# A change to a kernel

A Trainium2 kernel in Tile. Each change is traced through the code before it is run; then its result is given, and at the end why.

## The inputs

From the reference program:

~~~python
D_MODEL = 1024
BATCH = 1
SEQ = 512
DEPTH = 2
CHUNK = 64
GDN_HEADS = 8
GDN_DK = 128
GDN_DV = 128
GDN_CONV = 4
GDN_QK = GDN_HEADS * GDN_DK
GDN_V = GDN_HEADS * GDN_DV
GDN_IN = 2 * GDN_QK + 2 * GDN_V + 2 * GDN_HEADS
GDN_DT_MIN = 1e-3
GDN_DT_MAX = 1e-1
S5_GROUP = 16
S5_GROUPS = D_MODEL // S5_GROUP
S5_STATE = 64
S5_DT_MIN = 1e-3
S5_DT_MAX = 1e-1
D_FF = 11 * D_MODEL // 4
N_EXPERTS = 8
TOP_K = 2
D_FF_EXPERT = D_FF // 2
N_EVEN = (DEPTH + 1) // 2
N_ODD = DEPTH // 2
ALPHA = (2 * DEPTH) ** 0.25
BETA_INIT = (8 * DEPTH) ** -0.25
LN_EPS = 1e-5
NORM_EPS = 1e-6
HEAD_DIM = 64
A_HEADS = 6
A_NOPE = 64
A_ROPE = 32
A_V = 64
Q_LORA = 768
KV_LORA = 256
ROPE_THETA = 10000.0
B_HEADS = 6
DILATED_PATTERNS = ((128, 1), (512, 4), (2048, 16))
C_HEADS = 4
IDX_HEADS = 8
IDX_DIM = 64
TOPK_MAX = 256
Q_BLOCK = 128
A_WIDTH = A_HEADS * A_V
B_WIDTH = B_HEADS * HEAD_DIM
C_WIDTH = C_HEADS * HEAD_DIM
MIX_WIDTH = A_WIDTH + B_WIDTH + C_WIDTH
N_ALIBI = B_HEADS + C_HEADS
def setup_inputs(seed=0):
    out = dict(first_inputs(seed))
    for name, value in second_inputs(seed + 1).items():
        if name != "x":
            out[name + "_2"] = value
    return out
def setup_inputs(seed=0):
    import zlib
    import numpy as np
    out = dict(_drawn_inputs(seed))
    spreads = {}
    factors = {'gdn_norm_g': 6.693,
     's5_lam_re': 8.0,
     's5_lam_im': 3.652,
     's5_log_dt': 3.563,
     's5_b_re': 4.418,
     's5_b_im': 4.339,
     's5_c_re': 4.316,
     's5_c_im': 4.614,
     'moe_b_router': 8.0,
     'b_ada_2': 6.07,
     'q_norm_g_2': 8.0,
     'kv_norm_g_2': 8.0,
     'w_uk_2': 2.756}
    for name, (base, spread) in spreads.items():
        noise = np.random.default_rng([zlib.crc32(name.encode()), seed]).standard_normal(out[name].shape)
        drawn = base * np.exp(spread * noise) if base else spread * noise
        out[name] = jnp.asarray(drawn.astype(out[name].dtype))
    for name, factor in factors.items():
        out[name] = (out[name] * factor).astype(out[name].dtype)
    return out
~~~

## The kernel

This version passes the check below. Parts that the changes do not touch are left out, as marked.

~~~python
import math
from contextlib import ExitStack, nullcontext
from itertools import islice
import numpy as np
import concourse.bass as bass
import concourse.tile as tile
from concourse import mybir
from concourse._compat import with_exitstack
FT = mybir.dt.float32
FR = mybir.dt.float32r
I32 = mybir.dt.int32
U8 = mybir.dt.uint8
AF = mybir.ActivationFunctionType
OP = mybir.AluOpType
# ... lines 15 to 17 left out
D = 1024
# ... lines 19 to 21 left out
NE = 8
# ... lines 23 to 28 left out
        self.tiles, self.kp = tiles, kp
# ... lines 30 to 34 left out
class Core:
# ... lines 36 to 44 left out
        self.ps = pool("ps", 1, space=PSUM)
# ... lines 46 to 52 left out
    def bank_at(self, i, name):
        return self.ps.tile([128, 512], FT, tag=f"b{i}", name=name, bufs=1)
    def hi(self, dst, src, **kw):
        return self.nc.scalar.activation(dst, src, AF.Copy, **kw)
    def lo(self, dst, src, hi, eng=None):
        return (eng or self.nc.vector).tensor_tensor(dst, src, hi.bitcast(FT), op=OP.subtract)
    def weights(self, src, k, n, dst=None, pin=False, eng=None, alone=False):
# ... lines 60 to 62 left out
    def split(self, r, k, n, dst=None, pin=False, eng=None, alone=False, fine=False):
# ... lines 64 to 70 left out
                h = self.wpool.tile([128, 1024], FR, tag="wh", name="wh")[:, :m]
                l = self.wpool.tile([128, 1024], FR, tag="wl", name="wl")[:, :m]
# ... lines 73 to 84 left out
        mm = self.nc.tensor.matmul
        mm(ps, wh, xh, start=start, stop=False)
        mm(ps, wh, xl, start=False, stop=False)
        return mm(ps, wl, xh, start=False, stop=stop)
    def mm3s(self, ps, ah, al, wh, wl, start, stop):
        mm = self.nc.tensor.matmul
        mm(ps, ah, wh, start=start, stop=False)
        mm(ps, ah, wl, start=False, stop=False)
        return mm(ps, al, wh, start=False, stop=stop)
# ... lines 94 to 116 left out
        self.ident, self.tri_incl, self.tri_strict, self.ones = (self.cst[:, i, :] for i in range(4))
# ... lines 118 to 161 left out
        self.rows[hf] = [self.bank_at(b, "lnab")[:, :256] for b in banks[1:]]
# ... lines 163 to 220 left out
    def norm(self, g, b, tmp, banks, apart=False, parts=True, each=None, eps=LN_EPS, mod=None):
        self.rows = {}
# ... lines 223 to 233 left out
        else:
            first = self.ln_apply(0, *args, iter(()), None)
# ... lines 236 to 245 left out
    def last_tiles(self, jobs, residual, norm):
        last = None
        for hf in range(2):
            c = slice(256 * hf, 256 * hf + 256)
            for m, p, n, w in jobs:
                late = hf and m == 7
                with self.tc.issue_after(last.ins) if last else nullcontext(), self.tc.issue_after(self.ln_row.ins) if late and len(jobs) > 2 else nullcontext():
                    for k in range(n):
                        wh, wl, xh, xl = w(k)
                        now = self.mm3(p[:, c], wh, wl, xh[:, c], xl[:, c], k == 0, k == n - 1)
                last = now
# ... lines 257 to 267 left out
    def gdn(self, dram):
        with ExitStack() as ctx:
            g1 = ctx.enter_context(self.tc.tile_pool(name="g1", bufs=1))
            g2 = ctx.enter_context(self.tc.tile_pool(name="g2", bufs=2))
            self._gdn(g1, g2, dram)
    def _gdn(self, g1, g2, dram):
        nc, tc, A = self.nc, self.tc, self.A
        mm = nc.tensor.matmul
        sm = self.small
        ident = self.ident
# ... lines 278 to 312 left out
        def project(h, w=None):
# ... lines 314 to 316 left out
            for j in range(3):
                p = self.bank("pp", "pp")
                wh, wl = (w1, w1, w2)[j]
# ... lines 320 to 405 left out
        def blocks(t):
            return bass.AP(tensor=t.tensor, offset=t.offset, ap=[[16 * 128 + 16, 64], [128, 16], [1, 16]])
        def invert():
# ... lines 409 to 422 left out
            D = [g1.tile([128, 8, 128], FT, tag=f"D{i}", name=f"D{i}") for i in (0, 1)]
# ... lines 424 to 568 left out
        for pair in range(4):
            o, D = ready[pair]
# ... lines 571 to 609 left out
    def ffn(self):
        nc, tc, A = self.nc, self.tc, self.A
        with ExitStack() as ctx:
            f1 = ctx.enter_context(tc.tile_pool(name="f1", bufs=1))
# ... lines 614 to 616 left out
            for hf in range(2):
                hh = f1.tile([128, 11, T], FR, tag="hh", name="hh")
                hl = f1.tile([128, 11, T], FR, tag="hl", name="hl")
# ... lines 620 to 629 left out
                for f in range(11):
                    if f in ahead:
                        ps = ahead[f]
                    else:
                        w = self.weights(A["w_13"][hf * 11 + f], 8, 256)
                        ps = []
# ... lines 636 to 705 left out
        v.tensor_tensor(y, y, e.bitcast(FT), op=OP.mult)
    def s5_prep(self, b1, b2):
        nc, tc, A = self.nc, self.tc, self.A
        v, g = nc.vector, nc.gpsimd
        mm = nc.tensor.matmul
# ... lines 711 to 747 left out
        for s in range(8):
            nc.scalar.activation(rv[:, :, :, s], ap[:, :, 7 - s], AF.Copy)
# ... lines 750 to 759 left out
        for B in range(4):
# ... lines 761 to 764 left out
            nc.scalar.activation(tab[:, 2], er[:, q, None].to_broadcast([128, 8, 64]), AF.Copy)
# ... lines 766 to 784 left out
        for hb in range(8):
            q = slice(4 * hb, 4 * hb + 4)
# ... lines 787 to 792 left out
            nc.scalar.activation(ca[:, 1], ca[:, 1], AF.Copy, scale=-1.0)
            nc.gpsimd.dma_start(self.s5_ca[hb], ca)
# ... lines 795 to 799 left out
            for i in range(2):
                p = self.bank("pt", "pgt")
                for j in range(4):
                    nc.tensor.transpose(p[:, j * 128:(j + 1) * 128], gg[:, i, j].rearrange("p s c -> p (s c)"),
                                        self.ident)
                nc.scalar.activation(gt[:, :, i], p.rearrange("p (j n) -> p j n", n=128), AF.Copy)
            nc.scalar.dma_start(self.s5_g[hb], gt)
            bd = b2.tile([128, 2, 4, 32], FT, tag="s5bd", name="s5bd")
            g.memset(bd, 0.0)
            for i in range(2):
                for m in range(2):
                    r_ = slice(64 * m, 64 * m + 64)
                    nc.scalar.activation(bd[r_, i, :, 16 * m:16 * m + 16], bb[r_, i, q], AF.Copy)
            p = self.bank("pt", "pk")
            for j in range(4):
                for i in range(2):
                    mm(p[32 * j:32 * j + 32, :128], bd[:, i, j], ca[:, i, j, 0:8].rearrange("p t c -> p (t c)"),
                       start=(i == 0), stop=(i == 1), tile_position=(0, 32 * j))
            kp = b2.tile([128, 256], FT, tag="s5kp", name="s5kp")
            g.memset(kp[:, :128], 0.0)
            nc.scalar.activation(kp[:, 128:], p[:, :128], AF.Copy)
            nc.scalar.dma_start(self.s5_k[hb], kp)
# ... lines 822 to 827 left out
    def s5(self):
        nc, tc, A = self.nc, self.tc, self.A
        v, g = nc.vector, nc.gpsimd
        mm = nc.tensor.matmul
        with ExitStack() as ctx:
# ... lines 833 to 837 left out
            ident = self.ident
# ... lines 839 to 854 left out
            def project(B):
                with tc.issue_after(self.ln_mark.ins) if B == 1 else nullcontext():
                    w = self.weights(A["w_s5"][B], 8, 256, eng=g if B < 2 else None)
# ... lines 858 to 861 left out
                for mp, (p, prod) in enumerate(jobs):
# ... lines 863 to 865 left out
                    nc.scalar.activation(u32[:, B, :, mp], p.rearrange("p (j s) -> p s j", s=8), AF.Copy)
            def front(B):
                Gt, Tab = load_in(B)
                un = b2.tile([128, 8, 8, 16], FT, tag="un", name="un", bufs=1)
                for hf in range(2):
                    p = self.bank("fr", "pun")
                    for s in range(4):
                        nc.tensor.transpose(p[:, s * 128:(s + 1) * 128],
                                            u32[:, B, 4 * hf + s].rearrange("p m j -> p (m j)"), ident)
                    nc.scalar.activation(un[:, :, 4 * hf:4 * hf + 4].rearrange("p q s c -> p s q c"),
                                         p.rearrange("p (s q c) -> p s q c", q=8, c=16), AF.Copy)
                U = b2.tile([128, 8, 2, 64], FT, tag="U", name="U")
                for hf in range(2):
                    p = self.bank("fr", "pU")
                    for q in range(4):
                        nc.tensor.transpose(p[:, q * 128:(q + 1) * 128], un[:, 4 * hf + q].rearrange("p s c -> p (s c)"), ident)
                    nc.vector.tensor_copy(U[:, 4 * hf:4 * hf + 4].rearrange("p q m j -> p (q m j)"), p)
                pS = [self.bank("fr", f"pS{i}") for i in range(2)]
                for q in range(8):
                    for i in range(2):
                        for m in range(2):
                            mm(pS[i][64 * m:64 * m + 64, 64 * q:64 * q + 64],
                               Gt[:, q // 4, q % 4, i, 64 * m:64 * m + 64], U[:, q, m],
                               start=True, stop=True, tile_position=(0, 64 * m))
# ... lines 890 to 902 left out
            def back(B, U, Hs):
                Yn = b2.tile([128, 8, 8, 16], FT, tag="Yn", name="Yn", bufs=1)
                for hf in range(2):
                    Tt, Ca = load_out(B, hf)
                    p = self.bank("bk", "pY")
                    for qq in range(4):
                        q = 4 * hf + qq
                        for m in range(2):
                            o = p[64 * m:64 * m + 64, 128 * qq:128 * qq + 128]
                            ks = slice(64 * m, 64 * m + 64)
                            mm(o, U[:, q, m], Tt[:, 2 * qq + m], start=True, stop=False,
                               tile_position=(0, 64 * m))
                            for i in range(2):
                                mm(o, Hs[i][ks, q, 0:64],
                                   Ca[ks, i, qq, 1:9].rearrange("p t c -> p (t c)"),
                                   start=False, stop=(i == 1), tile_position=(64 * m, 64 * m))
                    nc.scalar.activation(Yn[:, :, 4 * hf:4 * hf + 4].rearrange("p t q c -> p q t c"),
                                         p.rearrange("p (q t c) -> p q t c", t=8, c=16), AF.Copy)
                ps = []
                for hf in range(2):
                    p = self.bank("bk", "pYt")
                    for t in range(4):
                        nc.tensor.transpose(p[:, t * 128:(t + 1) * 128], Yn[:, 4 * hf + t].rearrange("p q c -> p (q c)"), ident)
                    ps.append(p.rearrange("p (t m j) -> p t m j", m=2, j=64))
                ys = []
                for m in range(2):
                    mt = 2 * B + m
                    y = b2.tile([128, 64, 8], FT, tag="y", name="y")
                    for hf in range(2):
                        ts_ = slice(4 * hf, 4 * hf + 4)
                        v.scalar_tensor_tensor(y[:, :, ts_].rearrange("p j t -> p t j"), u32[:, B, ts_, m],
                                               dsk[:, mt:mt + 1], ps[hf][:, :, m], op0=OP.mult, op1=OP.add)
# ... lines 935 to 951 left out
            for mt in range(8):
                hid = u32[:, mt // 2].rearrange("p s m j -> p (s m j)")[:, mt % 2 * T:(mt % 2 + 1) * T]
                self.hi(self.xh[:, mt, :], hid)
                self.lo(self.xl[:, mt, :], hid, self.xh[:, mt, :])
    def moe(self):
        with ExitStack() as ctx:
            m1 = ctx.enter_context(self.tc.tile_pool(name="m1", bufs=1))
            m2 = ctx.enter_context(self.tc.tile_pool(name="m2", bufs=2))
            self._glu(m1, m2)
            self._moe(m1, m2)
    def _glu(self, m1, m2):
        nc, tc, A = self.nc, self.tc, self.A
        v = nc.vector
        mm = nc.tensor.matmul
        pin = tc.keep_in_program_order
        gr = m2.tile([128, D], FT, tag="y", name="gr")[:6]
# ... lines 968 to 970 left out
        gh = m2.tile([128, D], FR, tag="y", name="gh")[:6]
        self.hi(gh, gr)
        self.lo(gr, gr, gh)
        v.tensor_scalar(gr, gr, mk[:, 1:2], None, op0=OP.mult)
        self.gb = m1.tile([128, D], FR, tag="gb", name="gb")[:6]
# ... lines 976 to 978 left out
        dgw = m1.tile([128, 8, 137], FT, tag="hTl1", name="dgw")
        for m in range(8):
            nc.gpsimd.tensor_scalar(dgw[:, m, 0:128], self.ident, lg[:, m:m + 1], None, op0=OP.mult)
# ... lines 982 to 992 left out
        rn = self.rn = m1.tile([128, 4, 8, 137], FT, tag="xg1", name="rn")
        acc = m1.tile([128, T], FT, tag="xg0", name="acc2")
        self.s2 = self.bank("pt", "s2")
        s2a = self.s2a = self.mc.tile([128, 4], FT, name="s2a")
        tmp = lambda n: m2.tile([128, T], FT, tag="xg", name=n)
        for m in range(8):
            w = self.weights(A["w_glu"][m], 8, 256)
            ps = []
            for j in range(2):
                p = self.bank("pp", "pglu")
                ms = slice(j * 128, (j + 1) * 128)
                with tc.issue_after(last.ins) if m > 1 else nullcontext():
                    for k in range(8):
                        now = self.mm3(p, w[0][:, k, ms], w[1][:, k, ms], self.xh[:, k], self.xl[:, k], k == 0, k == 7)
                ps.append(p)
            last = now
            s = tmp("sg")
            nc.scalar.activation(s, ps[1], AF.Sigmoid)
            v.tensor_tensor(s, s, ps[0], op=OP.mult)
# ... lines 1012 to 1024 left out
            for hf in range(2):
# ... lines 1026 to 1029 left out
                nc.scalar.activation(rn[:, 2 * hf:2 * hf + 2, m], p, AF.Copy)
            if 0 < m < 7:
                for j in range(2):
                    self.ada_sum(m1, 2 * m - 2 + j)
    def _moe(self, m1, m2):
        nc, tc, A = self.nc, self.tc, self.A
        v, g = nc.vector, nc.gpsimd
        mm = nc.tensor.matmul
        pin = tc.keep_in_program_order
        ident = self.ident
# ... lines 1040 to 1043 left out
        def unit(e, n):
            cc, u = divmod(n, 2)
            if n < 12:
                t, k, w = A["moe13"], 4, 512 if cc < 5 else 256
                o = cc * 512 * 1024 + u * 4 * w * 128
# ... lines 1049 to 1052 left out
        regs = {}
        def which(e):
            if e == 0:
                return slice(0, 1)
            if e not in regs:
                regs[e] = nc.values_load(order[0:1, e:e + 1], engines=(mybir.EngineType.SP,), min_val=1, max_val=NE - 1)
            return bass.ds(regs[e], 1)
        ring = [self.raw.tile([128, 2048], FT, tag="raw", name="ring") for _ in range(3)]
        class Stream:
            def __init__(st, units, place):
                st.units, st.place, st.taken = units, place, 0
# ... lines 1064 to 1066 left out
            def take(st, late=False, **kw):
                i = st.taken
                st.taken += 1
# ... lines 1070 to 1074 left out
        main = Stream([(e, n) for e in range(NE) for n in range(18)], 0)
        for i in range(3):
            main.load(i)
        pre = self.xp.tile([128, 2, 2048], FR, tag="xl", name="pre")
# ... lines 1079 to 1081 left out
        main.load(3)
        main.load(4)
        main.take(dst=pre, pin=True, eng=g, late=True)
# ... lines 1085 to 1088 left out
        pin(v.tensor_scalar(mu, L[:, :, 8], 1.0 / D, None, op0=OP.mult))
# ... lines 1090 to 1092 left out
        pin(v.scalar_tensor_tensor(va, va, 1.0 / D, rs, op0=OP.mult, op1=OP.subtract))
# ... lines 1094 to 1096 left out
        cols = mc.tile([128, 4, 3, 2], FR, name="ncol")
# ... lines 1098 to 1101 left out
        for i in range(4):
            nc.tensor.transpose(prow[:6, i * 128:(i + 1) * 128], cols[:, i].rearrange("p a b -> p (a b)").bitcast(FT),
                                ident)
        rows = m2.tile([128, T], FR, tag="xg", name="rows")[:6]
        nc.scalar.activation(rows, prow[:6], AF.Copy)
# ... lines 1107 to 1137 left out
        hot = m2.tile([128, 4, 256], FR, tag="xg", name="hot")
# ... lines 1139 to 1142 left out
        xn = self.xp.tile([128, 4, D], FT, tag="xh", name="xn")
        nh = [m1.tile([128, D], FR, tag=f"hT{t}", name="nh") for t in ("h0", "l0", "h1", "l1")]
        nl = m1.tile([128, 2, D], FR, tag="raw4", name="nl")
        nl = [nl[:, 0], nl[:, 1]] + [m2.tile([128, D], FR, tag="y", name="nl") for _ in range(2)]
        XG = [m1.tile([128, 2, 8, 2, 128], FR, tag="xg0", name="xg")]
# ... lines 1148 to 1150 left out
        for hf in range(2):
            c = slice(512 * hf, 512 * hf + 512)
            ps = []
            for i in range(4):
                p = self.bank("pc", "pxn")
                mm(p, ident, rn[:, i, 4 * hf:4 * hf + 4, 0:128], start=True, stop=False)
                mm(p, rows[:, i * 128:(i + 1) * 128], self.gb[:, c], start=False, stop=True)
                ps.append(p)
            for i in range(4):
                col = rs[:, i:i + 1]
                nc.scalar.activation(nh[i][:, c], ps[i], AF.Copy, scale=col)
                pin(v.scalar_tensor_tensor(nl[i][:, c], ps[i], col, nh[i][:, c].bitcast(FT), op0=OP.mult, op1=OP.subtract))
                g.tensor_tensor(xn[:, i, c], nh[i][:, c].bitcast(FT), nl[i][:, c].bitcast(FT), op=OP.add)
                for k in range(4):
                    kk = 4 * hf + k
                    o = O[kk // 2][:, kk % 2 * 256:kk % 2 * 256 + 256]
                    ks = slice(kk * 128, kk * 128 + 128)
                    mm(o, nh[i][:, ks], hot[:, i], start=False, stop=False)
                    mm(o, nl[i][:, ks], hot[:, i], start=False, stop=(i == 3 and k % 2 == 1))
            for j in range(2 * hf, 2 * hf + 2):
                th, tl = (XG[0][:, a, 2 * j:2 * j + 2].rearrange("p k b n -> p (k b n)") for a in range(2))
                self.hi(th, O[j])
                pin(self.lo(tl, O[j], th))
        for i in range(4):
            nc.scalar.dma_start(self.xn_d[i * 128:(i + 1) * 128, :], xn[:, i])
        ring.append(m1.tile([128, 2048], FT, tag="raw4", name="ring"))
        main.load(5)
        main.load(6)
        XG.append(m1.tile([128, 2, 8, 2, 128], FR, tag="xg1", name="xg"))
# ... lines 1180 to 1186 left out
        hotT = m1.tile([128, 2, T], FR, tag="gb", name="hotT")
# ... lines 1188 to 1191 left out
        def sort():
            ids = rc[:, 1]
            pin(v.scalar_tensor_tensor(key, cnt, 2048.0, ids, op0=OP.mult, op1=OP.subtract))
            n = NE - 1
# ... lines 1196 to 1202 left out
        def lists():
# ... lines 1204 to 1230 left out
            for src, scale, dst in ((rc[:, 1], 1.0 / 256, order), (cnt, 1.0, cnti)):
# ... lines 1232 to 1234 left out
                pin(v.tensor_scalar(dst[:, 1:], cl[:, 1:], scale, None, op0=OP.mult))
# ... lines 1236 to 1252 left out
            v.tensor_tensor(own, own, gw, op=OP.mult)
            v.tensor_tensor(g7, own[:, 0], own[:, 1], op=OP.add)
            v.tensor_tensor(rest, rest, gw, op=OP.mult)
            v.tensor_scalar(own, rw, 1791.0, None, op0=OP.min)
            v.tensor_copy(rwi, own)
            v.tensor_reduce(most, cnt, op=OP.max, axis=AX.X)
            v.tensor_copy(mosti, most)
            p = self.bank("pc", "pq7")
            for i in range(4):
                self.row(p[:, i * 128:(i + 1) * 128], q7[:, i:i + 1])
            for b in range(2):
                v.tensor_scalar(hotT[:, b], p, self.slot[:, b:b + 1], None, op0=OP.is_equal)
        def place(e, b):
            return 2 * e + b if b < 2 else 16 + 2 * e + b - 2
        def fetch(blocks, e):
            xs = []
            for b in blocks:
                q = place(e, b)
                x = m2.tile([128, D], FT, tag="xg", name="xgn")
                g.indirect_dma_start(out=x, out_offset=None, in_=self.xn_d[:, :],
# ... lines 1273 to 1304 stand in the diff
            for cc in range(6):
                n = 512 if cc < 5 else 256
                if extra and cc == 0:
                    extra()
# ... lines 1309 to 1314 stand in the diff
                                  w[1][:, k], start=(kk == 0), stop=(kk == 7))
                for u in range(2):
                    ahead = first and cc == u == 0
# ... lines 1318 to 1331 stand in the diff
            for bi, b in enumerate(blocks):
                py[b] = [self.bank("pp", "py") if 2 * bi + j < 3 else self.bank("pt", "py") for j in range(2)]
            for u in range(6):
                w = weights.take(late=u == 5 and then is not None)
# ... lines 1336 to 1341 stand in the diff
                                      start=(kk == 0), stop=(kk == 10))
                if u == 0:
                    flush(5, "pc")
                if nxt and u == (4 if e == 0 else 2):
                    with tc.issue_after(last.ins):
                        nxt(got)
# ... lines 1348 to 1368 stand in the diff
            turn(fetch((2, 3), e), xt)
            expert(e, (2, 3), xt, weights)
            base = 2048.0 + 256 * e
            rel, in0, wt = (m2.tile([128, 2, 4], FT, tag=f"sp{i}", name="spill", bufs=1) for i in range(3))
            ri = m2.tile([128, 2, 4], I32, tag="sp3", name="spill", bufs=1)
            v.tensor_scalar(rel, rw, base, None, op0=OP.subtract)
            v.tensor_scalar(in0, rel, 0.0, None, op0=OP.is_ge)
            v.tensor_scalar(wt, rel, 256.0, None, op0=OP.is_lt)
            v.tensor_tensor(wt, wt, in0, op=OP.mult)
            v.tensor_tensor(wt, wt, gw, op=OP.mult)
            v.tensor_scalar(rel, rel, 0.0, 255.0, op0=OP.max, op1=OP.min)
            v.tensor_copy(ri, rel)
            src = self.yo_d
            for i in range(4):
                for j in range(2):
                    d = m2.tile([128, D], FT, tag="y", name="yspill")
                    g.indirect_dma_start(out=d, out_offset=None, in_=src[:, :],
                                         in_offset=bass.IndirectOffsetOnAxis(ap=ri[:, j, i:i + 1], axis=0))
                    v.scalar_tensor_tensor(xn[:, i], d, wt[:, j, i:i + 1], xn[:, i], op0=OP.mult, op1=OP.add)
        first = [Parts([p.rearrange("p (k n) -> p k n", n=512)], 4) for p in pre]
        for e in range(NE):
            if e == NE - 1:
                lo = m1.tile([128, 4, D], FT, tag="xg0", name="ylo")
                hi = [m2.tile([128, D], FT, tag=t, name="yhi") for t in ("y", "y", "xg", "xg")]
                for i in range(4):
                    for j, d in ((1, lo[:, i]), (0, hi[i])):
                        g.indirect_dma_start(out=d, out_offset=None, in_=self.y_d[0:1792, :],
                                             in_offset=bass.IndirectOffsetOnAxis(ap=rwi[:, j, i:i + 1], axis=0))
                start = None
                def nxt(_):
                    for i in range(4):
                        for j, d in ((1, lo[:, i]), (0, hi[i])):
                            pin(v.scalar_tensor_tensor(xn[:, i], d, rest[:, j, i:i + 1], xn[:, i], op0=OP.mult, op1=OP.add))
            else:
                start = lambda e=e: fetch((0, 1) if e == NE - 2 else (0,), e + 1)
                nxt = lambda xs, e=e: turn(xs, XG[(e + 1) % 2])
            if e == 2:
                n_most = nc.values_load(mosti[0:1, 0:1], min_val=0, max_val=T)
                with tc.If(n_most > 256):
                    others = Stream([(eo, n) for eo in range(NE) for n in range(18)] + [(e, n) for n in range(1, 7)], main.taken)
                    for i in range(6):
                        others.load(i)
                    for eo in range(NE):
                        spill(eo, others, XG[(e + 1) % 2])
                regs.clear()
            def then(e=e):
                if e + 1 < NE:
                    main.take(dst=pre)
                    main.load(main.taken + 4)
            n_e = nc.values_load(cnti[0:1, e:e + 1], min_val=0, max_val=T)
            if e:
                for k in (e, min(e + 1, NE - 1)):
# ... lines 1421 to 1433 stand in the diff
        sm1 = mc.tile([128, 4, 2], FT, name="sm1")
        sm2 = mc.tile([128, 4, 2], FT, name="sm2")
        ys = [own_y(b) for b in range(2)]
        junk = m1.tile([128, 2, 512], FT, tag="hTh0", name="junk")
        mu, va = t4("mu2"), t4("va2")
        lg_, lb_ = self.lnp(3)
        ls, lt = self.modulation(0, lg_, lb_)
        stat = None
        for hf in range(2):
            for i in (2 * hf, 2 * hf + 1):
                for j in range(2):
                    p = self.bank_at(2 * i + j, "pyo")
                    c = slice(512 * j, 512 * j + 512)
                    for b in range(2):
                        for a in range(2):
                            mm(p, hotT[:, b, i * 128:(i + 1) * 128], ys[b][a][:, c], start=(a + b == 0), stop=(a + b == 2))
                    with tc.issue_after(stat.ins) if hf else nullcontext():
                        v.scalar_tensor_tensor(y2[:, i, c], p, g7[:, i:i + 1], xn[:, i, c], op0=OP.mult, op1=OP.add,
                                               accum_out=sm1[:, i, j:j + 1])
                    nc.scalar.activation(junk[:, j], y2[:, i, c], AF.Square, accum_out=sm2[:, i, j:j + 1])
# ... lines 1454 to 1456 left out
            v.tensor_scalar(mu[:, q], mu[:, q], 1.0 / D, None, op0=OP.mult)
            v.tensor_tensor(rs[:, q], mu[:, q], mu[:, q], op=OP.mult)
            v.scalar_tensor_tensor(va[:, q], va[:, q], 1.0 / D, rs[:, q], op0=OP.mult, op1=OP.subtract)
# ... lines 1460 to 1469 left out
        for hf in range(2):
            cs_ = slice(256 * hf, 256 * hf + 256)
            for mp in range(4):
                p = self.bank_at(mp, "pxo")
                for j in range(2):
                    for i in range(2):
                        nc.tensor.transpose(p[:, 256 * j + 128 * i:256 * j + 128 * i + 128],
                                            y2[:, 2 * hf + i, (2 * mp + j) * 128:(2 * mp + j + 1) * 128], ident)
                for j in range(2):
# ... lines 1479 to 1481 left out
                    h = m1.tile([128, T], FT, tag=f"hT{'hl'[m % 2]}{m // 2 % 2}", name="h")[:, :256]
                    nc.scalar.activation(self.xh[:, m, cs_], pj, AF.Identity, bias=lt[:, c], scale=ls[:, c])
                    v.tensor_scalar(h, pj, ls[:, c], lt[:, c], op0=OP.mult, op1=OP.add)
                    self.lo(self.xl[:, m, cs_], h, self.xh[:, m, cs_])
# ... lines 1486 to 1488 left out
    def moe_begin(self, pool, dram):
# ... lines 1490 to 1498 left out
        self.slot = pool.tile([128, 2], FT, name="slot")
# ... lines 1500 to 1505 left out
        self.z1 = pool.tile([128, 1], FR, name="z1")
        nc.scalar.activation(self.z1, zero[:, 0:1].bitcast(FT), AF.Copy)
        zy = pool.tile([128, 256], FT, tag="zy", name="zy")
        g.memset(zy, 0.0)
        for e in range(NE):
            g.dma_start(self.y_d[256 * e + 128:256 * e + 256, :].rearrange("p (a n) -> p a n", n=256),
                        zy[:, None, :].to_broadcast([128, 4, 256]))
    def moe_scratch(self, dram):
        self.xn_d = dram.tile([T, D], FT, name="xn_d")
        self.x_d = [dram.tile([128, 8, T], FT, name=f"x_d{i}") for i in range(2)]
        self.y_d = dram.tile([NE * 256, D], FT, name="y_d")
        self.yo_d = dram.tile([256, D], FT, name="yo_d")
        self.list_d = dram.tile([NE * T, 1], I32, name="list_d")
# ... lines 1519 to 1522 left out
    def ada(self, pool):
# ... lines 1524 to 1528 left out
        nc.scalar.activation(sc, sc, AF.Silu)
# ... lines 1530 to 1581 left out
    def attend(self, s1, h, scores, vals, bias, scale, pv):
        nc, v = self.nc, self.nc.vector
        tc = self.tc
        PT = s1.tile([128, 13, 128], FT, tag="PT", name="PT", bufs=2)
        for i in range(4):
# ... lines 1587 to 1597 left out
            for j in range(i + 1):
                with tc.high_priority(): nc.tensor.transpose(tp[:, 128 * j:128 * j + 128], s[:, 128 * j:128 * j + 128], self.ident)
            dst = PT[:, i:4 * i + 1:3, :]
            src = tp[:, :n].rearrange("p (j n) -> p j n", n=128)
            nc.scalar.activation(dst, src, AF.Copy)
        hs = 64 * h
        for j in range(4):
            self.pv_last = nc.tensor.matmul(pv[hs:hs + 64, 128 * j:], vals[:, j], PT[:, 4 * j:3 * j + 4], start=(j == 0), stop=(j == 3),
                             tile_position=(0, hs))
    def _second(self, l, s1):
        nc, tc, A = self.nc, self.tc, self.A
        v, g = nc.vector, nc.gpsimd
        mm = nc.tensor.matmul
# ... lines 1611 to 1618 left out
        def unit(u):
            return self.weights(A["w2_in"][l, u], 8, 256)
        def project(w, j, tag="pp", ks=range(8)):
            p = self.bank(tag, "pp")
            ms = slice(128 * j, 128 * j + 128)
            for k in ks:
                self.mm3(p, w[0][:, k, ms], w[1][:, k, ms], xh[:, k], xl[:, k], k == ks[0], k == ks[-1])
# ... lines 1626 to 1636 left out
        def stack(s, p, scale=1.0):
            for j, (own, other) in enumerate(((lo_, up_), (up_, lo_))):
                self.hi(s[own, j], p[own], scale=scale)
                v.scalar_tensor_tensor(s[other, j], p[own], scale, s[own, j].bitcast(FT), op0=OP.mult, op1=OP.subtract)
        def scores(p, s, kh, kl, rs):
            mm(p, s, kh, start=True, stop=False)
            mm(p, s[rs], kl[rs], start=False, stop=True, tile_position=(rs.start, 0))
        iq = s1.tile([128, 6, T], FR, tag="K6", name="iq"), s1.tile([128, 2, T], FR, tag="va", name="iq")
        jobs = []
        for u in range(2):
            with tc.issue_after(self.ln_mark.ins) if l and u else nullcontext():
                w = self.weights(A["w2_in"][l, u], 8, 256, eng=g, alone=l == 0 and u)
# ... lines 1649 to 1654 left out
        p = project(self.weights(A["w2_ik"][l], 8, 128), 0, "free")
        ikh, ikl = (s1.tile([128, T], FR, tag="q", name="ik", bufs=2) for _ in range(2))
        for rs in (lo_, up_):
            self.hi(ikh[rs], p[lo_])
            self.lo(ikl[rs], p[lo_], ikh[lo_])
# ... lines 1660 to 1663 left out
        w = [self.weights(A["w2_nc"][l, u], 4, 264) for u in range(2)]
        for i in range(4):
            p = natural(w, 264, i, tag="free")
            nc.scalar.activation(vc[:, i], p[:, :256], AF.Copy)
# ... lines 1668 to 1688 left out
        mm(p, rep[64:128], kr[64:128], start=True, stop=True, tile_position=(64, 0))
        for par in range(2):
            rs = slice(64, 128) if par == 0 else slice(0, 64)
            for t in range(3):
                nc.scalar.activation(K6[rs, 2 * t + par], p[rs], AF.Copy)
        top(range(6))
        def pair(u, st):
# ... lines 1696 to 1698 left out
            for j, rs in enumerate((lo_, up_)):
                for dst in (lo_, up_):
                    self.hi(st[dst, 2 + j], p[rs])
                self.lo(st[rs, 4], p[rs], st[rs, 2 + j])
            return st
        X1 = s1.tile([128, 10, T], FR, tag="X1", name="X1")
        bv = s1.tile([128, 4, 384], FT, tag="bv", name="bv")
        new_ic = lambda: s1.tile([128, 5, T], FR, tag="ic", name="ic")
# ... lines 1707 to 1709 left out
        w = [self.weights(A["w2_nb"][l, u], 4, 384) for u in range(2)]
        for i in range(4):
            nc.scalar.activation(bv[:, i], natural(w, 384, i), AF.Copy)
        ckl = Parts([s1.tile([128, T], FR, tag="q", name="ckl", bufs=2).rearrange("p (k t) -> p k t", k=1) for _ in range(2)], 1)
        gt = self.xp.tile([128, 8, T], FT, tag="x32", name="gt")
        ckh = s1.tile([128, 2, T], FR, tag="tab", name="ckh")
        w = unit(7)
        cr, sq = gt[:, 6:8], gt[:, 0:2]
        for j in range(2):
            p = project(w, j)
            nc.scalar.activation(cr[:, j], p, AF.Copy, scale=self.qg[:, l, 6 + j:7 + j])
# ... lines 1721 to 1723 left out
        for j in range(2):
            v.tensor_tensor(cr[:, j], cr[:, j], R, op=OP.mult)
            self.hi(ckh[:, j], cr[:, j])
            last = self.lo(ckl[:, j], cr[:, j], ckh[:, j])
        with tc.issue_after(last.ins):
# ... lines 1729 to 1731 left out
        def gates(u, w=None, js=range(2)):
            w = w or unit(8 + u)
            for j in js:
                nc.scalar.activation(gt[:, 2 * u + j], project(w, j), AF.Silu)
# ... lines 1736 to 1740 left out
        w = self.weights(A["w2_uk"][l], 2, 384)
        for t in range(3):
# ... lines 1743 to 1746 left out
            nc.scalar.activation(K6[0:64, 2 * t], p[0:64], AF.Copy)
            v.tensor_copy(K6[64:128, 2 * t + 1], p[64:128])
        va = s1.tile([128, 4, 384], FT, tag="va", name="va")
        w = self.weights(A["w2_uv"][l], 2, 384)
        for i in range(4):
            nc.scalar.activation(va[:, i], natural([w], 384, i, 2, ckh, ckl), AF.Copy)
# ... lines 1753 to 1782 left out
        cq = s1.tile([128, 10, T], FR, tag="X1", name="cq"), s1.tile([128, 3, T], FR, tag="bv", name="cq")
        cq = [[cq[0][:, 5 * a + k] for k in range(5)] + [cq[1][:, a]] for a in range(2)]
        ss = s1.tile([128, T], FT, tag="q", name="ssq", bufs=2)
        for u in range(3):
            w = unit(12 + u)
            for j in range(2):
# ... lines 1789 to 1791 left out
                self.hi(cq[0][t], p, scale=gc)
# ... lines 1793 to 1805 left out
        for h in range(6):
            if h % 2 == 0:
                pv = self.bank("pv", "pv")
                w = self.weights(A["w2_uq"][l, h // 2], 6, 256)
# ... lines 1810 to 1822 left out
        for f in fs:
            self.hi(xh[:, f], gt[:, f])
            self.lo(xl[:, f], gt[:, f], xh[:, f])
# ... lines 1826 to 1840 left out
        for c in range(4):
            w = self.weights(A["w2_out"][l, c], 8, 256)
            for j in range(2):
                m = 2 * c + j
                if m > 3:
                    ms_ = slice(128 * j, 128 * j + 128)
                    jobs.append((m, self.bank("out", "pp"), 8, lambda k, w=w, ms_=ms_, xh=xh, xl=xl: (w[0][:, k, ms_], w[1][:, k, ms_], xh[:, k], xl[:, k])))
                    continue
# ... lines 1849 to 1868 left out
def fused_kernel(ctx, tc, A, out, dbg=None, stages=None):
    K = Core(ctx, tc, A, out, dbg)
    K.setup()
    dram = ctx.enter_context(tc.tile_pool(name="dram", bufs=1, space=DRAM))
# ... lines 1873 to 1875 left out
    with tc.tile_pool(name="pr1", bufs=1) as b1, tc.tile_pool(name="pr2", bufs=1) as b2:
# ... lines 1877 to 1880 left out
    with tc.tile_pool(name="mc", bufs=1) as mc:
# ... lines 1882 to 1887 left out
def _layout(v):
# ... lines 1889 to 1897 left out
    qk = np.concatenate([q.reshape(D, 8, 1, 128), k.reshape(D, 8, 1, 128)], axis=2).reshape(D, 2048)
# ... lines 1899 to 1909 left out
    w13 = np.concatenate([v["ffn_w1"][0].reshape(D, 22, 1, 128), v["ffn_w3"][0].reshape(D, 22, 1, 128)], axis=2)
    A["w_13"] = ktile(w13.reshape(D, 2 * FF), 256)
# ... lines 1912 to 1921 left out
    glu = v["s5_w_glu"][0].reshape(D, 2, 8, 128).transpose(0, 2, 1, 3).reshape(D, 2 * D)
    A["w_glu"] = ktile(glu, 256)
    w1, w3 = v["moe_w1"][0], v["moe_w3"][0]
    blocks = []
    for s in range(0, FE, 256):
        e = min(s + 256, FE)
        w = np.concatenate([w1[:, :, s:e], w3[:, :, s:e]], axis=2)
        blocks.append(w.reshape(NE, 2, 4, 128, -1).transpose(0, 1, 3, 2, 4).reshape(NE, -1))
    A["moe13"] = c(np.concatenate(blocks, axis=1))
    w2 = v["moe_w2"][0].reshape(NE, 11, 128, D)
    A["moe2"] = c(np.concatenate([w2[:, u:u + 2].transpose(0, 2, 1, 3).reshape(NE, -1) for u in range(0, 11, 2)], axis=1))
# ... lines 1933 to 1947 left out
    for l in range(2):
        sizes = (768, 256, 32, 384, 384, 384, 256, 256, 256, 512, 64, 8, 1024)
        cq, ckv, kr, qb, kb, vb, qc, kc, vc, qi, ki, wi, gate = np.split(v["w_in_2"][l], np.cumsum(sizes)[:-1], axis=1)
        pairs = lambda q, k: np.concatenate([q.reshape(D, -1, 1, 128), k.reshape(D, -1, 1, 128)], axis=2).reshape(D, -1)
        stacks["w2_in"].append(ktile(np.concatenate([qi, pairs(qb, kb), pairs(qc, kc), ckv, gate, cq], axis=1), 256))
        stacks["w2_ik"].append(ktile(np.concatenate([ki, kr, kr[:, swap]], axis=1), 128)[0])
        half = lambda w: w.reshape(2, 4, 128, -1).transpose(0, 2, 1, 3).reshape(2, 128, -1)
        stacks["w2_nc"].append(half(np.concatenate([vc, wi], axis=1)))
        stacks["w2_nb"].append(half(vb))
# ... lines 1957 to 1972 left out
    rows = []
    for h in range(10):
# ... lines 1975 to 1977 left out
        rows.append(np.where(d >= 0, b, -1e32))
# ... lines 1979 to 2009 left out
~~~

## The check

Each version is built for the chip and then run in the instruction-level simulator with its race detector on. The run must end, and the outputs must be finite and agree with the reference within bounds. A version can fail by a data race, a semaphore race, a deadlock, NaN or inf, wrong values, a read of memory that it has not written, or a refusal by the build. The simulator fills memory that was never written with NaN and refuses most reads of bytes that still belong to an earlier tile. Tile gives a tile its slot at its first write; tiles of one tag take their slots in the order in which the code first writes them, while other ready work may be reordered; a deadlock over slots is found when the kernel is built.

## Change 1, to the kernel above

~~~diff
--- before.py
+++ after.py
@@ -1273,32 +1273,53 @@
                                      in_offset=bass.IndirectOffsetOnAxis(ap=lst[:, q:q + 1], axis=0))
                 xs.append(x)
             return xs
-        def turn(xs, xt, b0=0):
+        def turn(xs, xt, b0=0, rows=128):
             for b, x in enumerate(xs, b0):
                 for hf in range(2):
                     p = self.bank("pc", "pxg")
                     for k in range(4):
                         kk = 4 * hf + k
-                        nc.tensor.transpose(p[:, k * 128:(k + 1) * 128], x[:, kk * 128:(kk + 1) * 128], ident)
+                        nc.tensor.transpose(p[:, k * 128:k * 128 + rows], x[:rows, kk * 128:(kk + 1) * 128], ident[:rows, :rows])
                     ks = slice(4 * hf, 4 * hf + 4)
-                    q = p.rearrange("p (k n) -> p k n", n=128)
-                    self.hi(xt[:, 0, ks, b], q)
-                    self.lo(xt[:, 1, ks, b], q, xt[:, 0, ks, b])
-        def expert(e, blocks, xt, weights, start=None, nxt=None, first=(), then=None, extra=None):
+                    q = p.rearrange("p (k n) -> p k n", n=128)[:, :, :rows]
+                    th, tl = (xt[:, 0, ks, b, c:c + 64] for c in (0, 64)) if rows == 64 else (xt[:, a, ks, b] for a in range(2))
+                    self.hi(th, q)
+                    self.lo(tl, q, th)
+        def expert(e, blocks, xt, weights, start=None, nxt=None, first=(), then=None, extra=None, half=None):
             over = blocks[0] > 1
             mine = fetch((1,), e) if 0 < e < NE - 1 and 1 in blocks else None
             got = start() if start and not extra else None
-            hT = {b: [m1.tile([128, 11, 128], FR, tag=f"hT{t}{b % 2}", name="hT") for t in "hl"] for b in blocks}
+            hT = {b: [m1.tile([128, 11, 128], FR, tag=f"hT{t}{b % 2}", name="hT") for t in "hl"[:1 + (b != half)]] for b in blocks}
             hb = {}
+            if half and not mine:
+                v.tensor_copy(xt[:, 0, :, half, 64:128], xt[:, 1, :, half, 0:64])
+            if half:
+                folds = m1.tile([128, 2, 512], FT, tag="hTl1", name="folds")
+            rows = {b: 64 if b == half else 128 for b in blocks}
+            def stacked(p, x, wh, wl, first, last):
+                if first:
+                    mm(p, x, wh, start=True, stop=False)
+                last_ = mm(p[:64], x[:, :64], wl, start=False, stop=False)
+                return last_ if first else mm(p, x, wh, start=False, stop=last)
+            def fold(dst, p):
+                nc.scalar.activation(dst, p[64:128], AF.Copy)
+                v.tensor_tensor(dst, p[0:64], dst, op=OP.add)
             def flush(cc, tag="pp"):
                 nk = 2 if cc < 5 else 1
                 p = self.bank(tag, "phT")
                 for bi, b in enumerate(blocks):
+                    r = rows[b]
                     for j in range(nk):
                         c = (bi * nk + j) * 128
-                        nc.tensor.transpose(p[:, c:c + 128], hb[cc, b][:, j * 128:(j + 1) * 128], ident)
+                        nc.tensor.transpose(p[:, c:c + r], hb[cc, b][:r, j * 128:(j + 1) * 128], ident[:r, :r])
                 for bi, b in enumerate(blocks):
                     q = p[:, bi * nk * 128:(bi + 1) * nk * 128]
+                    if b == half:
+                        q = q.rearrange("p (k n) -> p k n", n=128)[:, :, :64]
+                        th, tl = (hT[b][0][:, 2 * cc:2 * cc + nk, c:c + 64] for c in (0, 64))
+                        self.hi(th, q)
+                        self.lo(tl, q, th)
+                        continue
                     th, tl = (t[:, 2 * cc:2 * cc + nk].rearrange("p k n -> p (k n)") for t in hT[b])
                     self.hi(th, q)
                     self.lo(tl, q, th)
@@ -1309,6 +1330,11 @@
                     got = start()
                 ps = {b: self.bank("pc", "ph") for b in blocks}
                 def product(w, u, b):
+                    if b == half:
+                        for k in range(4):
+                            kk = 4 * u + k
+                            stacked(ps[b][:, :n], xt[:, 0, kk, b], w[0][:, k], w[1][:, k], kk == 0, kk == 7)
+                        return
                     for k in range(4):
                         kk = 4 * u + k
                         self.mm3s(ps[b][:, :n], xt[:, 0, kk, b % 2], xt[:, 1, kk, b % 2], w[0][:, k],
@@ -1318,14 +1344,18 @@
                     w = first if ahead else weights.take(pin=bool(mine) and cc == 1, fine=bool(first) and cc == 0)
                     for b in blocks:
                         if ahead and b and mine:
-                            turn(mine, xt, 1)
+                            turn(mine, xt, 1, rows[1])
                         product(w, u, b)
                 h2 = n // 2
                 for b in blocks:
+                    r, p = rows[b], ps[b]
+                    if b == half:
+                        p = folds[:64, cc % 2]
+                        fold(p[:, :n], ps[b][:, :n])
                     s = m2.tile([128, 256], FT, tag="sl", name="sl")
-                    nc.scalar.activation(s[:, :h2], ps[b][:, :h2], AF.Silu)
+                    nc.scalar.activation(s[:r, :h2], p[:r, :h2], AF.Silu)
                     hb[cc, b] = m2.tile([128, 256], FT, tag="hb", name="hb", bufs=4)
-                    v.tensor_tensor(hb[cc, b][:, :h2], s[:, :h2], ps[b][:, h2:n], op=OP.mult)
+                    v.tensor_tensor(hb[cc, b][:r, :h2], s[:r, :h2], p[:r, h2:n], op=OP.mult)
                 if cc:
                     flush(cc - 1)
             py = {}
@@ -1336,6 +1366,11 @@
                 for k in range(2 if u < 5 else 1):
                     kk = 2 * u + k
                     for b in blocks:
+                        if b == half:
+                            for j in range(2):
+                                c = slice(512 * j, 512 * j + 512)
+                                last = stacked(py[b][j], hT[b][0][:, kk], w[0][:, k, c], w[1][:, k, c], kk == 0, kk == 10)
+                            continue
                         for j in range(2):
                             c = slice(512 * j, 512 * j + 512)
                             last = self.mm3s(py[b][j], hT[b][0][:, kk], hT[b][1][:, kk], w[0][:, k, c], w[1][:, k, c],
@@ -1348,21 +1383,28 @@
             if then:
                 then()
             for b in blocks:
+                r, p = rows[b], py[b]
+                if b == half:
+                    y = folds.rearrange("p a n -> p (a n)") if e == NE - 1 else m2.tile([128, D], FT, tag="y", name="y")
+                    p = [y[:64, 512 * j:512 * j + 512] for j in range(2)]
+                    for j in range(2):
+                        fold(p[j], py[b][j])
                 if e == NE - 1 and not over:
                     yh, yl = own_y(b)
                     for j in range(2):
                         c = slice(512 * j, 512 * j + 512)
-                        self.hi(yh[:, c], py[b][j])
-                        self.lo(yl[:, c], py[b][j], yh[:, c])
+                        self.hi(yh[:r, c], p[j])
+                        self.lo(yl[:r, c], p[j], yh[:r, c])
                     continue
-                y = m2.tile([128, D], FT, tag="y", name="y")
-                nc.scalar.activation(y[:, :512], py[b][0], AF.Copy)
-                v.tensor_copy(y[:, 512:], py[b][1])
+                if b != half:
+                    y = m2.tile([128, D], FT, tag="y", name="y")
+                    nc.scalar.activation(y[:, :512], py[b][0], AF.Copy)
+                    v.tensor_copy(y[:, 512:], py[b][1])
                 if over:
                     nc.scalar.dma_start(self.yo_d[128 * (b - 2):128 * (b - 1), :], y)
                 else:
                     o = 128 * place(e, b)
-                    nc.scalar.dma_start(self.y_d[o:o + 128, :], y)
+                    nc.scalar.dma_start(self.y_d[o:o + r, :], y[:r])
         def own_y(b):
             return [XG[1][:, a].rearrange("p k b n -> p (k b n)")[:, b * D:(b + 1) * D] for a in range(2)]
         def spill(e, weights, xt):
@@ -1421,13 +1463,18 @@
                     which(k)
             at, known = main.taken, dict(regs)
             extra = (lists, gates, None)[min(e, 2)]
+            def arm(blocks, half=None):
+                main.taken = at
+                regs.clear()
+                regs.update(known)
+                expert(e, blocks, XG[e % 2], main, start, nxt, first, then, extra, half)
             with tc.If(n_e > 128) as two:
-                expert(e, (0, 1), XG[e % 2], main, start, nxt, first, then, extra)
-            main.taken = at
-            regs.clear()
-            regs.update(known)
+                with tc.If(n_e > 192) as full:
+                    arm((0, 1))
+                with full.Else():
+                    arm((0, 1), 1)
             with two.Else():
-                expert(e, (0,), XG[e % 2], main, start, nxt, first, then, extra)
+                arm((0,))
             regs.clear()
             regs.update(known)
         y2 = m1.tile([128, 4, D], FT, tag="xg0", name="y2")
~~~

### Trace

1. Hunks in order.
- `turn` gains `rows`: bank `pc`, narrower transposes, and for 64 rows both halves go to `xt[:, 0, ks, b]`.
- `expert` gains `half`: `hT` loses its low tile for that block, `folds` is added under tag `hTl1`, and a copy inside `xt`, `stacked`, `fold` and a new `flush` path are added.
- `product` takes a stacked path into the `ph` bank.
- The gate stage goes through `folds`; `s` and `hb` are used to row `r`.
- The second product goes through `stacked` into the `py` banks.
- The output uses `folds` or a `y` tile, with a row-limited DMA to `y_d`.
- `arm` and a nested `If(n_e > 192)` give three arms.

2. `turn` at `rows=64`. Input `x[:64, 128 cols]` with `ident[:64, :64]` gives 128 partitions by 64 columns at `p[:, k*128:k*128+64]`. Does `q` read columns never written? It is cut by `[:, :, :rows]`, so it reads only k*128..k*128+63. The targets are `xt[:, 0, ks, b, 0:64]` and `64:128`, each [128, 4, 64], the shape of `q`. At `rows=128` the slices are the old ones. Both generators are unpacked at once, so `c` and `a` are not stale. Closed.

3. Who fills `xt[:, 0, :, 1]` in the half arm? For e = 1..6, `mine = fetch((1,), e)` holds and `turn(mine, xt, 1, rows[1])` runs with `rows[1]` = 64, before `product(w, 0, 1)`; all 128 columns of each kk are written, kk = 0..7.
For e = 0, `XG[0]` was filled in the normal layout from `O[j]`. For e = 7, `fetch((0, 1) ...)` at e = 6 and `turn(xs, XG[1])` fill both blocks with 128 rows. There `mine` is None, so `v.tensor_copy(xt[:, 0, :, half, 64:128], xt[:, 1, :, half, 0:64])` moves the low parts of slots 0..63 into columns 64..127. Source and destination differ in index `a`, so they do not overlap. The overwritten high parts belong to slots 64..127 of block 1, unoccupied when n_e <= 192. Both sides are `FR` and start at partition 0. Closed.

4. `stacked` arithmetic. Columns 0..63 of `x` are high, 64..127 low. `mm(p, x, wh)` puts high·wh in rows 0..63 and low·wh in rows 64..127; `mm(p[:64], x[:, :64], wl)` adds high·wl to rows 0..63. `fold` sums the halves: the three terms of `mm3s`.
Flags: kk = 0 issues the full product with `start=True` first, then the wl product. At kk = 1..6 wl comes first, then wh, both accumulating. At kk = 7 the final full product carries `stop=True`. In the second stage kk runs 0..10 with stop at 10. The Trainium skill's PSUM page says a first matmul clears its bank over the quadrants written and sets the bits of its columns there. Here the first covers all four quadrants and the columns are identical, so the 64-row matmul always finds its bits set. No other group starts in that bank, since each block and each `j` has its own. Closed.

5. Operand legality of the 64-row matmul: K = 128, M = 64, output start partition 0, output N = 512 or 256, within one bank. Widths: at cc = 5, `ps[b][:, :n]` has 256 and the weight unit is 256 wide too. Closed.

6. `fold`: ScalarE reads PSUM partitions 64..127 and writes SBUF 0..63. Is such a shift usable? It is a contiguous dim 0 with a start of its own for each operand; the passing lines `self.hi(st[dst, 2 + j], p[rs])` show the same shift lowering with both halves. VectorE then takes `p[0:64]` from PSUM and `dst` from SBUF: one PSUM tensor input, as the PSUM page requires. Both touch one bank, but the VectorE read depends on `dst`, so the two are ordered. Closed.

7. Gate stage. `p = folds[:64, cc % 2]`, 512 wide; `fold(p[:, :n], ...)` writes all n columns. `s[:64, :h2]` and `p[:64, h2:n]` start at partition 0 both, so the quadrant hazard of two SBUF inputs does not arise. cc = 0, 1, 2 use halves 0, 1, 0, with the reuse a tracked dependency. `hb[:64]` is written and `flush` transposes `hb[:r]` with `ident[:r, :r]`. Closed.

8. `flush` for block 1, cc < 5: nk = 2, c = 256 and 384, 64 columns each. `q` spans 256..511, cut to `:64` of each 128. `hT[1][0][:, 2cc:2cc+2, 0:64]` and `64:128` are filled; cc = 5 fills kk = 10. All 11 by 128 columns exist before the second stage reads them. Block 0's K = 128 and block 1's K = 64 transposes share the bank; both start at row 0 and use overlapping array rows, and neither accumulates. Closed.

9. Slot of `folds`. Tag `hTl1`: 2·512·4 = 4096 bytes against 11·128·4 = 5632 for `hT`, so no growth. Could it deadlock on the single slot? In the half arm `"hl"[:1 + (b != half)]` gives block 1 only `hTh1`, so no second tile of the tag is written in that arm. The previous holder (`nh` or the previous expert's tile) has only readers that come earlier. First write moves from `flush(0)` to cc = 0's fold, after `extra()`; the body of `lists` is partly left out, and the printed part uses no such tag. No cycle found.

10. Output. For e < 7, `y` is an `m2` tile under `y`, block 0 then block 1, two slots as before. Only `y[:64]` is written and only `y[:r]` is sent. Do rows 64..127 of that `y_d` block hold NaN? `moe_begin` zeroes `y_d[256 * e + 128:256 * e + 256]` for each e, so the gathers find zeros at worst.
For e = 7 slots `y` and `xg` are held by `hi`, and `folds` serves as `y`, avoiding a wait on those four tiles. Its last gate readers precede, and dependencies on one tile are tracked.

11. Does the end read unwritten `own_y(1)` rows 64..127? `ys[b][a][:, c]` reads all 128 partitions of `XG[1]`. Those bytes belong to the same tile and were written with finite activations at step 3 for both blocks and both `a`. `hotT` is zero for slots no token holds, so finite times zero adds nothing. The single-block arm leaves all of block 1 in that state.

12. Arms. `arm` resets `main.taken = at` and `regs` before every call, the reset that stood between the arms. `two.Else()` follows `two`, `full.Else()` follows `full`. `n_e` is loaded outside both. After the last arm `main.taken` is the one-block count; the arms take the same units, `w = weights.take` being per cc/u and not per block. `spill` passes no `half`, so `rows` is 128 and `hT` has two tiles. Lines inside `Stream` are left out; nothing printed keeps other per-arm state.

13. Weighing: no fault was met. The riskiest access is the full 128-column stationary read `xt[:, 0, kk, b]` after a 64-row turn; it is closed by writing the low half to `64:128`, and by the `tensor_copy` where `mine` is None. Remaining risk lies in the three-arm nesting and the left-out stream lines. The forecast is a pass.

Verdict before the run: it passes the check (chance of passing: 82 in 100).

### Result

The version passed the check. It also gave the right result on a Trainium2 chip.

## Why change 1 passed

A near version deadlocked:

~~~text
DeadlockException: Deadlock detected!
Tile y_31506 (needed by I-31507, InstActivation from kernel.py::1300) is waiting for a slot of tag 'y' (without tag= or offset=, a tile's tag is its name) of pool 'm2' (bufs=2); all of that tag's slots are held by yhi_30117, yhi_30118.
If the tiles on a line above must be live at the same time, raise bufs= for their tag or give some of them another tag.
  line 2055, in kernel: with tile.TileContext(nc, schedule_with_timeline_sim=True) as tc:
~~~

From that version to this one (the hunks that bear on the fault; 3 others are left out):

~~~diff
--- before.py
+++ after.py
@@ -1388,5 +1386,5 @@
                 r, p = rows[b], py[b]
                 if b == half:
-                    y = m2.tile([128, D], FT, tag="y", name="y")
+                    y = folds.rearrange("p a n -> p (a n)") if e == NE - 1 else m2.tile([128, D], FT, tag="y", name="y")
                     p = [y[:64, 512 * j:512 * j + 512] for j in range(2)]
                     for j in range(2):
~~~

The place most likely to break is the `y` tile that the half block needs in the last expert. At `e == NE - 1` the gathers fill `hi`, two of whose tiles carry tag `y` of pool `m2`, which has `bufs=2`. They are made before `with tc.If(n_e > 128) as two:`, and `nxt` reads them inside each arm.

The near version wrote `y = m2.tile([128, D], FT, tag="y", name="y")` for the half block in every expert. Its message says `y_31506`, needed by `I-31507`, waits for a slot while `yhi_30117` and `yhi_30118` hold both. The instruction is the `InstActivation` of `fold`, the tile's first write.

The reads in this arm come earlier, at `u == 2`, so program order alone does not explain the wait. The likely reason is that a release depends on all accessors of a tile, those in the other arms included, so no slot comes free inside an arm. The message names the holders, not this step.

The passing line takes `folds.rearrange("p a n -> p (a n)")` when `e == NE - 1`. It holds 2·512 = 1024 = `D` columns in tag `hTl1`, which block 1's `hT` leaves free in that arm. The full blocks take no `m2` tile of tag `y` there, because `continue` precedes their `y`.

The rule, that a tile needs a free slot of its tag at its first write, is in the section on the check and in the message.

The trace in hindsight. The forecast was right. Step 10 decided it: "`folds` serves as `y`", with step 9 showing `hTl1` free. One detail of step 10 is false: "avoiding a wait on those four tiles". A tile of tag `y` competes only with the two `hi` tiles of tag `y`; the other two carry `xg`. It also treated as a mere wait what the near run shows to be a deadlock, and step 13 ranked the stationary read of `xt` above it.

The result settles the tag order of step 9, the partition shift of step 6 and the nesting of three arms. Step 12 rested on the left-out lines of `Stream`, and step 9 partly on those of `lists`.

To carry over. When a new branch arm allocates a tile, list the tiles of the same tag that were made before the branch and are read inside its arms. If they fill `bufs`, as `yhi` does here in the last expert, raise `bufs=` for their tag or give the new tile, or some of them, storage from another tag.
